# A change to a kernel

A Trainium2 kernel in raw Bass. Each change is traced through the code before it is run; then its result is given, and at the end why.

## The inputs

From the reference program:

~~~python
D_MODEL = 1024
BATCH = 1
SEQ = 1024
DEPTH = 1
MLA_HEADS = 8
QK_NOPE = 64
QK_ROPE = 32
V_HEAD = 64
Q_LORA = 256
KV_LORA = 128
ROPE_THETA = 10000.0
Q_BLOCK = 128
MLA_WIDTH = MLA_HEADS * V_HEAD
RWKV_HEADS = 8
RWKV_HEAD = 64
RWKV_WIDTH = RWKV_HEADS * RWKV_HEAD
DECAY_LORA = 64
A_LORA = 64
GATE_LORA = 128
GN_EPS = 64e-5
N_BRANCHES = 2
MIX_WIDTH = MLA_WIDTH + RWKV_WIDTH
FFN_HIDDEN = 2816
CONV_WIDTH = 3
NORM_EPS = 1e-6
MLA_COLS = Q_LORA + KV_LORA + QK_ROPE
RWKV_COLS = 3 * RWKV_WIDTH + A_LORA + 2 * DECAY_LORA + 2 * GATE_LORA
GATE_COLS = N_BRANCHES * D_MODEL
IN_COLS = MLA_COLS + RWKV_COLS + GATE_COLS
GLA_HEADS = 4
GLA_DK = 64
GLA_DV = 128
GLA_QK_WIDTH = GLA_HEADS * GLA_DK
GLA_WIDTH = GLA_HEADS * GLA_DV
GATE_RANK = 16
GATE_NORMALIZER = 16.0
CHUNK = 64
CONV_WIDTH_2 = D_MODEL // 2
CONV_GROUPS = 8
CONV_K = 3
MIX_WIDTH_2 = GLA_WIDTH + CONV_WIDTH_2
D_FF = int(math.ceil(8 * D_MODEL / 3 / 256) * 256)
COL_Q = GLA_QK_WIDTH
COL_K = GLA_QK_WIDTH
def setup_inputs(seed=0):
    out = dict(first_inputs(seed))
    for name, value in second_inputs(seed + 1).items():
        if name != "x":
            out[name + "_2"] = value
    return out
def setup_inputs(seed=0):
    import zlib
    import numpy as np
    out = dict(_drawn_inputs(seed))
    spreads = {}
    factors = {'q_a_norm_g': 8.0,
     'kv_a_norm_g': 8.0,
     'qn_norm_g': 8.0,
     'qr_norm_g': 8.0,
     'kn_norm_g': 8.0,
     'kr_norm_g': 8.0,
     'w2': 57.617,
     'ln_x_b': 14.53,
     'ffn_conv_b': 4.086,
     'b_gate_2': 8.0,
     'gla_norm_g_2': 24.45,
     'norm2_g_2': 5.06,
     'norm_f_g_2': 8.028,
     'a0': 6.959,
     'k_k': 5.621,
     'k_a': 5.123,
     'ln_x_g': 5.934,
     'norm_ffn_g': 2.739}
    for name, (base, spread) in spreads.items():
        noise = np.random.default_rng([zlib.crc32(name.encode()), seed]).standard_normal(out[name].shape)
        drawn = base * np.exp(spread * noise) if base else spread * noise
        out[name] = __import__('jax').numpy.asarray(drawn.astype(out[name].dtype))
    for name, factor in factors.items():
        out[name] = (out[name] * factor).astype(out[name].dtype)
    return out
~~~

## The kernel

This version passes the check below. Parts that the changes do not touch are left out, as marked.

~~~python
from contextlib import ExitStack
import math
import numpy as np
import concourse.bass as bass
from concourse import mybir
F32 = mybir.dt.float32
FR = mybir.dt.float32r
I32 = mybir.dt.int32
ACT = mybir.ActivationFunctionType
ALU = mybir.AluOpType
AX = mybir.AxisListType
P = 128
# ... lines 13 to 15 left out
FF = 2816
NF = FF // P
# ... lines 18 to 26 left out
def const_table():
# ... lines 28 to 31 left out
    one, two = (r // 16) == (g // 16), (r // 32) == (g // 32)
    half = (p // 64) == (f // 64)
# ... lines 34 to 51 left out
class Plan:
    def __init__(self, nc, ctx):
        self.nc, self.ctx = nc, ctx
        self.sems, self.value, self.frees, self.place, self.before, self.ends = {}, {}, {}, {}, {}, {}
# ... lines 56 to 65 left out
    def at(self, name, *key):
        if self.counting:
            return None, 1
        name, key = self.same.get((name, key), (name, key))
        return self.sems[name], self.value[name, key]
# ... lines 71 to 97 left out
        self.plan, self.e, self.name, self.seen, self.now = plan, e, name, {}, None
    def wait_ge(self, sem, value):
        if sem is not None and self.seen.get(id(sem), 0) < value:
            self.seen[id(sem)] = value
            self.e.wait_ge(sem, value)
    def sig(self, name, *key, frees=None):
        self.now = (name, key)
        if frees is not None and self.plan.counting:
            self.plan.frees.setdefault(frees, []).append(self.now)
        return self.plan.mark(name, key, 1)
    def also(self, name, *key):
        self.plan.same[name, key] = self.now
    def close(self, *label):
        self.plan.ends[label] = self.now
# ... lines 112 to 168 left out
def program(nc, a, out):
    ctx = ExitStack()
    with ctx:
        plan = Plan(nc, ctx)
        at, end, dma = plan.at, plan.end, plan.dma
# ... lines 174 to 206 left out
        TO, FSTB = region(room, "TO", 12288, FR), region(room, "FST", 2048)
# ... lines 208 to 210 left out
        ps = ctx.enter_context(nc.psum_tensor("ps", [P, 8, 512], F32))
# ... lines 212 to 241 left out
        def take(pe, *key, n=1, banks=BANKS):
            b = plan.next_place(banks, key, n)[1]
            for tok in plan.releases(key):
                pe.wait_ge(*tok)
            return b
        def bank(*key):
            return plan.place.get(key, BANKS[0])[1]
# ... lines 249 to 269 left out
        def cp(e, o, x):
            return e.e.activation(o, x, ACT.Copy)
        def tt(e, o, x, y, op):
            return e.e.tensor_tensor(o, x, y, op)
# ... lines 274 to 331 left out
        def norm1_ve(ve):
            ve.e.memset(sm(8, 1), 1.0).then_inc(*ve.sig("ve_norm1", "one"))
# ... lines 334 to 364 left out
        def norm1_ae(ae):
            ae.wait_ge(*at("ve_norm1", "one"))
            ae.e.activation(sm(8, 1), sm(8, 1), ACT.Sqrt).then_inc(*ae.sig("ae_norm1", "table"))
            def high(t):
                for h in range(2):
                    ae.wait_ge(*at("ve_norm1", "ht", t, h))
                    cp(ae, HH3[:, 4 * h:4 * h + 4, t * P:(t + 1) * P], v3(NT1[h], 4)).then_inc(*ae.sig("ae_norm1", "hi", t, h))
            def weights(i):
                g = slice(4 * i, 4 * i + 4)
                ae.wait_ge(*at(f"dma_wm{i}", 0))
                cp(ae, WMH3[:, g, :], WM3[:, g, :]).then_inc(*ae.sig("ae_norm1", "wm", i))
# ... lines 376 to 397 left out
        def projected(ae, t):
            ae.wait_ge(*at("pe_mla", "mc", t))
            cp(ae, MC3[:, t, :], ps[:, bank("mc", t), 0:416]).then_inc(*ae.sig("ae_mla", "mc", t, frees=("mc", t)))
# ... lines 401 to 406 left out
        def first_hi(ae, s):
# ... lines 408 to 410 left out
            cp(ae, HI[s % 2], wtile(*FIRST[s])).then_inc(*ae.sig("ae_first", s))
# ... lines 412 to 514 left out
        def mla_ve(ve):
# ... lines 516 to 573 left out
            for h in range(8):
                for n, dst in enumerate((HQT[h % 3], HKT[h % 3])):
# ... lines 576 to 578 left out
                    ve.e.tensor_copy(dst[:, 0:512], ps[0:96, bank("hT", h, n, 0), :]).then_inc(
# ... lines 580 to 602 left out
        def mla_ae(ae):
# ... lines 604 to 611 left out
            for t in range(NT):
                for hh in range(2):
                    ae.wait_ge(*at("pe_mla", "q", t, hh))
                    cp(ae, Q3[:, t, hh * 384:(hh + 1) * 384], ps[:, bank("q", t, hh), 0:384]).then_inc(
# ... lines 616 to 627 left out
            for h in range(8):
                if h == 1:
                    gates_ae(ae, 17, 18)
                for n, dst in enumerate((HQT[h % 3], HKT[h % 3])):
# ... lines 632 to 634 left out
                    cp(ae, dst[:, 512:1024], ps[0:96, bank("hT", h, n, 1), :]).then_inc(
# ... lines 636 to 673 left out
        UL = [AR[:, 12288 + 1024 * i:13312 + 1024 * i] for i in range(4)]
# ... lines 675 to 698 left out
        def shift_ae(ae):
            mla_over(ae)
            for ft in range(16):
# ... lines 702 to 704 left out
                for h in range(2):
                    ae.wait_ge(*at("pe_rw", "proj", ft, h))
                    cp(ae, RAW[s][0:n, 1 + 512 * h:513 + 512 * h], ps[0:n, bank("rw", ft, h), :]).then_inc(
                        *ae.sig("ae_rw", "raw", ft, h, frees=("rw", ft, h)))
                first_hi(ae, 11 + ft)
                ae.wait_ge(*at("ae_rw", "raw", ft, 1))
# ... lines 711 to 713 left out
                if 1 <= ft < 13:
                    for g in range(2):
# ... lines 716 to 722 left out
                        cp(ae, u, v3(ps[:, bank("uT", ft - 1, g), :], 4)).then_inc(
                            *ae.sig("ae_rw", "uT", ft - 1, g, frees=("uT", ft - 1, g)))
                if ft >= 12:
# ... lines 726 to 728 left out
                    ae.e.activation(ul, ul, ACT.Tanh if ft < 14 else ACT.Sigmoid).then_inc(*ae.sig("ae_rw", "ul", ft))
        def shift_ve(ve):
# ... lines 731 to 738 left out
            for ft in range(16):
# ... lines 740 to 743 left out
                dst = U2[s] if ft < 12 else UL[ft - 12]
# ... lines 745 to 771 left out
        def shift_sp(sp):
            mla_over(sp)
            for i, (dst, src) in enumerate(((KKB, a["k_k"][0:1, :]), (KAB, a["k_a"][0:1, :]), (RKB, a["r_k"][0:1, :]),
                             (A0B, a["a0"][0:1, :]), (W0F, a["w0"][0:1, :]), (W0B, a["w0"][1:2, :]))):
                sp.e.dma_start(dst, row(src)).then_inc(*dma("dma_rows", i))
# ... lines 777 to 813 left out
        def prep_ae(ae):
            ae.wait_ge(*at("ve_rw", "rn", NT - 1))
            ae.e.activation(RN, RN, ACT.Sqrt).then_inc(*ae.sig("ae_rw", "rn"))
            for t in range(NT):
                for nm, _, _, _, _, j in LORA:
                    ae.wait_ge(*at("ve_rw", "lora", t, nm))
                    ae.e.activation(WB[t % 2][j], WB[t % 2][j], ACT.Sigmoid).then_inc(*ae.sig("ae_rw", "sig", t, nm))
# ... lines 821 to 929 left out
        def skip(*_):
            pass
# ... lines 932 to 987 left out
        def att_ae(ae):
# ... lines 989 to 996 left out
            def transp(i):
                for g in range(2):
# ... lines 999 to 1004 left out
                    cp(ae, apt(i)[:, 512 * g:512 * g + 512], ps[:, bank("pT", i, g), :]).then_inc(
                        *ae.sig("ae_att", "pT", i, g, frees=("pT", i, g)))
            def pv(m):
# ... lines 1008 to 1011 left out
                cp(ae, AOT[h % 2][:, q * P:(q + 1) * P], ps[:, bank("pv", m), 0:P]).then_inc(
# ... lines 1013 to 1025 left out
        ROWS = slice(0, 64), slice(64, 128)
# ... lines 1027 to 1074 left out
        def scan_sp(sp, d):
            c = SC[d]
            def load(i):
                t = tile_of(d, i)
                for dst, j in ((c.sg, 5 + d), (c.r, 0), (c.k2, 1), (c.kkn, 3)):
                    sp.e.dma_start(dst, rw_d[t, j]).then_inc(*dma(f"dma_ld{d}", i, j))
# ... lines 1081 to 1099 left out
        def scan_pe(pe, d):
            c, PEs, VEs, AEs, GEs = SC[d], f"pe_s{d}", f"ve_s{d}", f"ae_s{d}", f"ge_s{d}"
            src, dst = ROWS[d], ROWS[1 - d]
# ... lines 1103 to 1273 left out
        def scan_ve(ve, d):
            c, PEs, VEs, AEs, GEs = SC[d], f"pe_s{d}", f"ve_s{d}", f"ae_s{d}", f"ge_s{d}"
            src, dst = ROWS[d], ROWS[1 - d]
# ... lines 1277 to 1294 left out
            ve.e.memset(c.TT[dst, :, src], 0.0).then_inc(*ve.sig(VEs, "TT0"))
# ... lines 1296 to 1313 left out
            for i in range(8):
# ... lines 1315 to 1325 left out
                for u in range(2):
# ... lines 1327 to 1356 left out
                    tt(ve, c.TT[dst, :, dst], v3(ps[dst, b, 0:256], 4), c.X2[dst, 1], ALU.add).then_inc(
# ... lines 1358 to 1363 left out
                    ve.e.tensor_copy(c.TT[src, :, dst], v3(ps[src, bank(PEs, "B", i, u), 0:256], 4)).then_inc(*done("B", i, u))
# ... lines 1365 to 1379 left out
        def scan_ae(ae, d):
            c, PEs, VEs, AEs, GEs = SC[d], f"pe_s{d}", f"ve_s{d}", f"ae_s{d}", f"ge_s{d}"
            src, dst = ROWS[d], ROWS[1 - d]
            def copy(o, x, nm, i, u):
                ae.wait_ge(*at(PEs, nm, i, u))
                cp(ae, o, x).then_inc(*ae.sig(AEs, nm, i, u, frees=(PEs, nm, i, u)))
# ... lines 1386 to 1396 left out
            for i in range(8):
                ae.wait_ge(*at(PEs, "T", i, 1))
                cp(ae, c.ART[:, :, 1, :], hv(bank(PEs, "T", i, 1))).then_inc(*ae.sig(AEs, "T", i, 1, frees=(PEs, "T", i, 1)))
                yield
                ae.wait_ge(*at(PEs, "T", i, 3))
                cp(ae, c.KT, hv(bank(PEs, "T", i, 3))).then_inc(*ae.sig(AEs, "T", i, 3, frees=(PEs, "T", i, 3)))
# ... lines 1403 to 1481 left out
        def half(h):
            return slice(512 * h, 512 * h + 512)
# ... lines 1484 to 1688 left out
        def outb_ae(ae, sp):
            for h in range(2):
                for n in range(8):
# ... lines 1692 to 1694 left out
                    cp(ae, HL3[:, n, half(h)], mix(n, half(h))).then_inc(*ae.sig("ae_mix", "hi", h, n))
# ... lines 1696 to 1721 left out
        class Split:
            def __init__(self, one):
                self.one_of, self.made, self.used = one, 0, 0
            def one(self):
                if self.made < len(todo):
                    self.one_of(self.made)
                    self.made += 1
            def take(self):
                if self.made == self.used:
                    self.one()
                self.used += 1
                return self.used - 1
            def next(self):
                i = self.take()
                self.one()
                return i
            def skip(self, n):
                assert self.made == self.used
                self.made, self.used = self.made + n, self.used + n
# ... lines 1741 to 1747 left out
        def split_ae(ae):
            def one(i):
                ae.wait_ge(*(loaded_w("split", i) if i else at("dma_wfirst", 0)))
                if i - first["tok2"] in (0, 1):
                    ae.wait_ge(*at("pe_f1", "dn", 69 if i == first["tok2"] else 75))
                elif i >= 2:
                    ae.wait_ge(*at("pe_split", i - 2))
                cp(ae, whi(i), whole(i)).then_inc(*ae.sig("ae_split", i))
            return Split(one)
        def split_ve(ve):
            def one(i):
                ve.wait_ge(*at("ae_split", i))
                tt(ve, wlo(i), whole(i), whi(i).bitcast(F32), ALU.subtract).then_inc(
                    *ve.sig("ve_split", i, frees=("w", "split", i) if i else None))
# ... lines 1762 to 1766 left out
        def norm_pe(pe, nm, banks):
            def half_(t, h):
# ... lines 1769 to 1772 left out
                x.then_inc(*pe.sig("pe_" + nm, t, h))
# ... lines 1774 to 1776 left out
        def norm_ve(ve, nm, gain, over, kept=False):
            def rows(t):
                ss = sm(t, 1)
                ve.wait_ge(*at("ae_" + nm, "sq", t))
                ts(ve, ss, ss, 1.0 / D, EPS, ALU.mult, ALU.add).then_inc(*ve.sig("ve_" + nm, "ms", t))
                ve.wait_ge(*at("ae_" + nm, "rms", t))
# ... lines 1783 to 1785 left out
            def rest(t, h):
                hi, lo = [z[:, 4 * h:4 * h + 4, t * P:(t + 1) * P] for z in (HH3, HL3)]
                ve.wait_ge(*at("ae_" + nm, "hi", t, h))
                tt(ve, lo, normal(t, h, kept), hi.bitcast(F32), ALU.subtract).then_inc(*ve.sig("ve_" + nm, "lo", t, h))
            def half_(t, h):
# ... lines 1791 to 1796 left out
                ve.wait_ge(*at("pe_" + nm, t, h))
# ... lines 1798 to 1806 left out
        def norm_ae(ae, nm, row_ready, over, kept=False):
            def rows(t):
# ... lines 1809 to 1812 left out
                if t >= 2:
                    ae.wait_ge(*at("pe_" + nm, t - 2, 1))
                ae.e.activation(NTMP[t % 2], xt(t), ACT.Square, accum_out=ss).then_inc(*ae.sig("ae_" + nm, "sq", t))
                ae.wait_ge(*at("ve_" + nm, "ms", t))
                ae.e.activation(ss, ss, ACT.Sqrt).then_inc(*ae.sig("ae_" + nm, "rms", t))
            def half_(t, h):
                ae.wait_ge(*at("ve_" + nm, "t", t, h))
                cp(ae, HH3[:, 4 * h:4 * h + 4, t * P:(t + 1) * P], normal(t, h, kept)).then_inc(
                    *ae.sig("ae_" + nm, "hi", t, h))
# ... lines 1822 to 1836 left out
        def sums_ge(ge, nm):
            for j in range(4):
                k1, k2 = [v3(xt(j), 8)[:, 4 * h:4 * h + 4, :] for h in range(2)]
                l1, l2 = [v3(xt(j + 4), 8)[:, 4 * h:4 * h + 4, :] for h in range(2)]
                ge.wait_ge(*at("ve_" + nm, "lo", j + 4, 1))
                tt(ge, k1, l1, k1, ALU.subtract).then_inc(*ge.sig("ge_" + nm, "T", 1, j))
                ge.wait_ge(*at("ge_" + nm, "T", 1, j))
                tt(ge, l1, l2, l1, ALU.subtract).then_inc(*ge.sig("ge_" + nm, "T", 3, j))
                ge.wait_ge(*at("ge_" + nm, "T", 3, j))
                tt(ge, l2, l2, k1, ALU.subtract).then_inc(*ge.sig("ge_" + nm, "T", 2, j))
# ... lines 1847 to 1852 stand in the diff
            ve.wait_ge(*at("ae_" + nm, "T", i, j))
            tt(ve, token_part(i, 1)[:, :, j * P:(j + 1) * P], token_sum(i, j),
               token_part(i, 0)[:, :, j * P:(j + 1) * P].bitcast(F32), ALU.subtract).then_inc(*ve.sig("ve_" + nm, "T", i, j))
        def feat_pe(pe, sp, nm, key, h_ready, ncol=P, step=8, banks=BANKS, final=False):
            i = sp.take() if final else sp.next()
            wh, wl = v3(whi(i), 8), v3(wlo(i), 8)
            for h in range(2):
# ... lines 1860 to 1863 left out
                for k in range(8):
                    mm(pe, o, wh[:, k, :], HL3[:, k, half(h)], k == 0, False)
                    mm(pe, o, wl[:, k, :], HH3[:, k, half(h)], False, False)
                    x = mm(pe, o, wh[:, k, :], HH3[:, k, half(h)], False, k == 7)
                    if k == 7 and h == 0:
                        x.then_inc(*pe.sig("pe_" + nm, *key, h))
                    elif k == 7:
                        x.then_inc(*pe.sig("pe_split", i))
                        pe.also("pe_" + nm, *key, h)
                    if k % step == step - 1:
                        yield
        def tok_pe(pe, sp, bk, nm, nk, ncols, ah3, al3, a_ready, evac, from_norm=False, banks=MAIN, also=None):
            for tg in range(2):
                if from_norm:
                    bk.need(tg)
                for nh in range(ncols):
                    bs = []
                    for q in range(nk // 2):
                        i = sp.next()
# ... lines 1883 to 1886 left out
                        for n in range(8):
# ... lines 1888 to 1902 left out
                            elif k == nk - 1:
                                x.then_inc(*pe.sig("pe_" + nm, tg * 4 + j, nh))
# ... lines 1905 to 1910 left out
        def tok_steps(sp, bk, nk, ncols, evac, from_norm=False):
# ... lines 1912 to 1923 left out
        def add_rows(ve, bk, nm, x_ready):
            def evac(t, nh):
                z = X[:, t * D + nh * 512:t * D + nh * 512 + 512]
                ve.wait_ge(*at("pe_" + nm, t, nh))
# ... lines 1928 to 1939 left out
        RAWF = [W1[:, 0:1026], W1[:, 1026:2052]]
        F0 = 2
        FIRST2 = [FSTB[:, 1024 * f:1024 * f + 1024] for f in range(2)]
# ... lines 1943 to 1946 left out
        LEAD = 3
# ... lines 1948 to 1981 left out
        def part_hi(ae, f_, n):
            f, p = SEQ[n]
            nm, i = "f" + f_, first[f_] + 2 * f
            if n < 4:
                ae.wait_ge(*at("pe_split", first[f_] + 2 * F0 - 2 + slot(n) // 2))
            else:
                ae.wait_ge(*at("pe_" + nm, "it", n - 4))
            if p in (1, 2):
                ae.wait_ge(*loaded_w("split", i))
            elif p == 4:
                ae.wait_ge(*loaded_w("split", i + 1))
            else:
                ae.wait_ge(*at("ge_" + nm, "S", f, p))
            cp(ae, part_slot(f_, n)[0], whole_part(f_, f, p)).then_inc(*ae.sig("ae_" + nm, "it", n))
        def part_lo(ve, f_, n):
            f, p = SEQ[n]
            nm = "f" + f_
            hi, lo = part_slot(f_, n)
            ve.wait_ge(*at("ae_" + nm, "it", n))
            tt(ve, lo, whole_part(f_, f, p), hi.bitcast(F32), ALU.subtract).then_inc(
                *ve.sig("ve_" + nm, "it", n, frees=("w", "split", first[f_] + 2 * f + (p == 4)) if p in (3, 4) else None))
        def ffn_ge(ge, f_, start_label):
# ... lines 2004 to 2029 left out
            def hidden(f):
                if f >= F0:
                    ge.wait_ge(*at("ve_" + nm, "silu", f))
                    ge.wait_ge(*at("ve_" + nm, "c22", f))
                    ge.wait_ge(*at("ae_" + nm, "c21", f))
                    tt(ge, UP[f % 3], UP[f % 3], GP[f % 2], ALU.mult).then_inc(*ge.sig("ge_" + nm, "h", f))
                    ge.wait_ge(*at("ge_" + nm, "h", f))
                else:
                    ge.wait_ge(*at("ve_" + nm, "up", f, 1))
                k = f // 2
                x, y, _ = pair(k)
                if f % 2:
                    ge.e.dma_start(a["h_d"][k][:, 512:1536], y).then_inc(*dma("dma_st1", f_, k))
                else:
                    ge.e.dma_start(a["h_d"][k][:, 0:512], x[:, 0:512]).then_inc(*dma("dma_st0", f_, k))
# ... lines 2045 to 2054 left out
                hs(3, k, z[:, 1024:1536], x[:, 0:512], x[:, 512:1024], ALU.subtract)
            def last_sums(k):
                x, y, z = pair(k)
                hs(1, k, z[:, 0:512], x[:, 512:1024], y[:, 512:1024], ALU.add)
                ge.wait_ge(*at("ge_" + nm, "hs", 3, k))
                hs(2, k, z[:, 512:1024], y[:, 512:1024], z[:, 1024:1536], ALU.subtract)
                ge.wait_ge(*at("ge_" + nm, "hs", 2, k))
                hs(4, k, z[:, 1536:2048], y[:, 0:512], z[:, 512:1024], ALU.subtract)
# ... lines 2063 to 2076 stand in the diff
                    last_sums((f - 2) // 2)
            hidden(NF - 2)
            first_sum(NF // 2 - 1)
            hidden(NF - 1)
            last_sums(NF // 2 - 1)
            for i in (3, 4):
                for k in range(NF // 2):
                    weight_sum(ge, f_, i, k)
        DOWN = [(p, k) for p in (1, 2, 3, 6, 5, 7, 4) for k in range(NF // 2)]
# ... lines 2086 to 2093 left out
        QUARTER = {"11": WIDE[0:11], "12": WIDE[11:22], "22": WIDE[22:32] + [AB[:, 9728:10240]],
                   "21": [AB[:, 4096 + 512 * k:4608 + 512 * k] for k in range(NF // 2)]}
# ... lines 2096 to 2101 left out
        QSEM = tuple(f"dma_gt{i}" for i in range(4)) + tuple(f"dma_of{i}" for i in range(4, 8))
# ... lines 2103 to 2115 left out
        def down_hi(ae, f_, n):
            nm, (p, k) = "f" + f_, DOWN[n]
            o = down_slot(f_, n)
            if n < 4:
                ae.wait_ge(*at("pe_" + nm, "it", (PLACE[NF - 1, 6], len(SEQ) - 3, len(SEQ) - 2, len(SEQ) - 1)[n]))
            elif n == 73:
                ae.wait_ge(*at("dma_uv0", f_, NF // 2 - 1))
            else:
                ae.wait_ge(*at("pe_" + nm, "dn", n - 4))
            ae.wait_ge(*at(f"dma_of{n % 4}", f_, n))
            cp(ae, o[0], hraw(n)).then_inc(*ae.sig("ae_" + nm, "dh", n))
# ... lines 2127 to 2130 left out
            cp(ae, o[2], quarter(OF_PRODUCT[p], k)).then_inc(*ae.sig("ae_" + nm, "dw", n))
        def down_lo(ve, f_, n):
            nm, (p, k) = "f" + f_, DOWN[n]
            o = down_slot(f_, n)
            ve.wait_ge(*at("ae_" + nm, "dh", n))
            tt(ve, o[1], hraw(n), o[0].bitcast(F32), ALU.subtract).then_inc(*ve.sig("ve_" + nm, "dh", n))
            ve.wait_ge(*at("ae_" + nm, "dw", n))
# ... lines 2138 to 2163 left out
        def down_add(ve, f_, p, which):
            nm, letter = "f" + f_, "b" if p in (2, 3, 5) else "a"
            th, nh = ADDS[p][which]
            for j in range(4):
                t = 4 * th + j
                ve.wait_ge(*at("pe_" + nm, "dn", DAT[p, NF // 2 - 1], j))
# ... lines 2170 to 2183 left out
        def ffn_sp(sp, f_, then):
            i0, nm = first[f_], "f" + f_
            weights_sp(sp, i0, i0 + 44)
            def weight(m):
# ... lines 2188 to 2190 left out
                if q == "11":
                    sp.wait_ge(*at("pe_" + nm, "it", PLACE[NF - 1, 1 if k < 8 else 2]))
                else:
                    sp.wait_ge(*at("pe_" + nm, "it", len(SEQ) - 1))
# ... lines 2195 to 2197 left out
            def hidden(n):
                p, k = DOWN[n]
                if n >= 4:
                    sp.wait_ge(*at("ve_" + nm, "dh", n - 4))
                else:
                    sp.wait_ge(*at("pe_" + nm, "it", PLACE[NF - 1, 6]))
                sp.wait_ge(*stored_part(f_, p, k))
                c = 512 * HCOL[p]
                sp.e.dma_start(hraw(n), a["h_d"][k][:, c:c + 512]).then_inc(*dma(f"dma_of{n % 4}", f_, n))
# ... lines 2207 to 2211 left out
            for n in range(len(DOWN) - 4):
# ... lines 2213 to 2216 left out
                if n in XLOADS:
                    t = XLOADS[n]
                    ffn_half_over(sp, f_)
                    for name in ("dma_st0", "dma_st1", "dma_uv0"):
                        sp.wait_ge(*at(name, f_, NF // 2 - 1))
# ... lines 2222 to 2226 left out
        def ffn_pe(pe, sp, bk, f_, h_ready, then, start_label):
# ... lines 2228 to 2230 left out
            for x, i in enumerate(ws):
# ... lines 2232 to 2236 left out
                for k in range(8):
                    mm(pe, o, wh[:, k, :], HL3[:, k, half(0)], k == 0, False)
                    mm(pe, o, wl[:, k, :], HH3[:, k, half(0)], False, False)
                    m = mm(pe, o, wh[:, k, :], HH3[:, k, half(0)], False, k == 7)
                    if k == 7:
                        m.then_inc(*pe.sig("pe_" + nm, 0, x, 0))
# ... lines 2243 to 2246 left out
            for g in range(2):
                pe.wait_ge(*at("ae_" + start_label, "hi", NT - 1, g))
                for x, i in enumerate(ws):
                    wh, wl = v3(whi(i), 8), v3(wlo(i), 8)
                    for k in range(4 * g, 4 * g + 4):
                        mm(pe, second[x], wl[:, k, :], HH3[:, k, half(1)], k == 0, False)
                        mm(pe, second[x], wh[:, k, :], HH3[:, k, half(1)], False, False)
                        if k % 2:
                            bk.step()
            for g in range(2):
                pe.wait_ge(*at("ve_" + start_label, "lo", NT - 1, g))
                for x, i in enumerate(ws):
                    wh = v3(whi(i), 8)
                    for k in range(4 * g, 4 * g + 4):
                        m = mm(pe, second[x], wh[:, k, :], HL3[:, k, half(1)], False, k == 7)
# ... lines 2262 to 2269 stand in the diff
                for x in range(2):
                    for _ in feat_pe(pe, sp, nm, (1, x), h_ready, banks=others, final=x == 1):
                        pass
            sp.skip(2 * (NF - F0))
            def moving(p, part):
                if p in (1, 2):
                    return (HH3, HL3)[part][:, 4 * (p - 1):4 * p, half(0)]
# ... lines 2277 to 2288 stand in the diff
                else:
                    b = bank(nm, "a", f)
                    pe.wait_ge(*at("ae_" + nm, {6: "z1", 7: "z2", 4: "z3"}[p], f))
                if f == F0 and p >= 4:
                    pe.wait_ge(*at("ve_" + start_label, "T", {4: 4, 5: 1, 6: 2, 7: 3}[p], 3))
                for k in range(4):
                    mm(pe, ps[:, b, :], wh[:, k, :], ml[:, k, :], k == 0 and p in (1, 2, 5), False, lax=True)
                    mm(pe, ps[:, b, :], wl[:, k, :], mh[:, k, :], False, False, lax=True)
                    x = mm(pe, ps[:, b, :], wh[:, k, :], mh[:, k, :], False, k == 3, lax=True)
                x.then_inc(*pe.sig("pe_" + nm, "it", n))
            pe.close("half" + f_, "pe")
            then(pe)
            down_pe(pe, bk, f_)
        def down_pe(pe, bk, f_):
            nm = "f" + f_
            late = [("ps", bank(nm, x, NF - 1)) for x in "bac"]
            main = sorted(MAIN, key=lambda b: late.index(b) if b in late else -1)
            banks = {"a": main[0:4], "b": sorted(main[4:6] + list(SIDE), key=lambda b: late.index(b) if b in late else -1)}
            def product(n, j):
# ... lines 2308 to 2318 left out
                x = mm(pe, o, hh[:, js], wh, False, k == NF // 2 - 1, lax=True)
                if j == 3:
                    x.then_inc(*pe.sig("pe_" + nm, "dn", n))
                    if k == NF // 2 - 1:
                        pe.also("pe_" + nm, "dn", n, j)
                elif k == NF // 2 - 1:
                    x.then_inc(*pe.sig("pe_" + nm, "dn", n, j))
# ... lines 2326 to 2345 left out
        def down_steps(sp, bk, f_, split, sums, add, tail):
            for n in range(len(DOWN)):
                if n + LEAD < len(DOWN):
                    split(n + LEAD)
                sums(n)
                next(tail, None)
# ... lines 2352 to 2357 left out
                if n == 73:
                    sp.one()
# ... lines 2360 to 2364 left out
        def ffn_over(e, f_):
            for g in ("pe", "ve", "ae", "ge"):
                e.wait_ge(*end("ffn" + f_, g))
        def first_steps(sp, bk):
            sp.take()
            sp.take()
            for h in range(2):
# ... lines 2372 to 2412 stand in the diff
                    ae.wait_ge(*at("ve_" + nm, "conv", f))
                    ae.e.activation(x, g, ACT.Sigmoid).then_inc(*ae.sig("ae_" + nm, "sig", f))
                else:
                    ae.wait_ge(*at("ve_" + nm, "c12", f))
                    if f >= F0 + 2:
                        ae.wait_ge(*at("ge_" + nm, "h", f - 2))
                    ae.e.activation(g, x, ACT.Sigmoid).then_inc(*ae.sig("ae_" + nm, "sig", f))
            for n, (f, p) in enumerate(SEQ):
                if n + LEAD < len(SEQ):
# ... lines 2422 to 2427 stand in the diff
                        sigmoid(f - 2)
                    ae.wait_ge(*at("pe_" + nm, "it", n))
                    if f > F0:
                        ae.wait_ge(*at("ve_" + nm, "c11", f - 1))
                    cp(ae, Z1, b).then_inc(*ae.sig("ae_" + nm, "z1", f))
                elif p == 6:
                    ae.wait_ge(*at("pe_" + nm, "it", n))
                    if f >= F0 + 2:
                        ae.wait_ge(*at("ve_" + nm, "c12", f - 2))
                    elif f == F0:
                        for i in (2, 3, 4):
                            ae.wait_ge(*at("ve_" + start_label, "T", i, 3))
                    cp(ae, Z2[f % 2], b).then_inc(*ae.sig("ae_" + nm, "z2", f))
                elif p == 7:
                    ae.wait_ge(*at("pe_" + nm, "it", n))
                    if f > F0:
                        ae.wait_ge(*at("ve_" + nm, "c22", f - 1))
                    cp(ae, Z3, b).then_inc(*ae.sig("ae_" + nm, "z3", f))
                elif p == 4:
                    ae.wait_ge(*at("pe_" + nm, "it", n))
                    up_free(ae, f_, f, start_label)
                    cp(ae, UP[f % 3][:, 0:512], b).then_inc(*ae.sig("ae_" + nm, "c21", f, frees=(nm, "a", f)))
            def rest():
                sigmoid(NF - 2)
# ... lines 2452 to 2454 left out
                sigmoid(NF - 1)
                ae.close("half" + f_, "ae")
                ae.e.activation(sm(8, 1), sm(8, 1), ACT.Sqrt).then_inc(*ae.sig("ae_" + nm, "table"))
            then(ae)
            down_steps(sp, bk, f_, lambda n: down_hi(ae, f_, n), skip, lambda p, which: (4 + j for j in range(4)), rest())
        def ffn_ve(ve, sp, bk, f_, then, start_label):
            conv, nm = f_ == "1", "f" + f_
# ... lines 2462 to 2465 left out
            if conv:
                for i, x in enumerate(RAWF):
# ... lines 2468 to 2470 left out
            def conv1(f, raw, dst):
                ts(ve, dst, raw[:, 1:1025], pc["cw1"][:, f:f + 1], pc["cb"][:, f:f + 1], ALU.mult,
                   ALU.add).then_inc(*ve.sig("ve_" + nm, "c1", f))
            def conv0(f, raw, dst):
                ve.wait_ge(*at("ve_" + nm, "c1", f))
                stt(ve, dst, raw[:, 0:1024], pc["cw0"][:, f:f + 1], dst, ALU.mult,
                    ALU.add).then_inc(*ve.sig("ve_" + nm, "c0", f))
            def conv2(f, raw, dst):
# ... lines 2479 to 2520 stand in the diff
                tt(ve, g, g, RAWF[f % 2][:, 1:1025], ALU.mult).then_inc(*ve.sig("ve_" + nm, "silu", f))
            for n, (f, p) in enumerate(SEQ):
                if n + LEAD < len(SEQ):
# ... lines 2524 to 2529 stand in the diff
                    if f >= 2:
                        ve.wait_ge(*(at("ve_" + nm, "silu", f - 2) if f >= F0 + 2 else at("ve_" + nm, "up", f - 2, 1)))
                    tt(ve, RAWF[f % 2][:, 1:513], ps[:, bank(nm, "b", f), :], Z1, ALU.add).then_inc(
                        *ve.sig("ve_" + nm, "c11", f, frees=(nm, "b", f)))
                elif p == 3:
                    ve.wait_ge(*at("pe_" + nm, "it", n))
                    ve.wait_ge(*at("ae_" + nm, "z2", f))
                    tt(ve, RAWF[f % 2][:, 513:1025], ps[:, bank(nm, "c", f), :], Z2[f % 2], ALU.add).then_inc(
                        *ve.sig("ve_" + nm, "c12", f, frees=(nm, "c", f)))
                elif p == 4 and F0 + 1 <= f < NF - 1:
                    silu(f - 1)
                elif p == 6 and conv and f > F0:
                    ve.wait_ge(*at("ve_" + nm, "c12", f - 1))
                    if f - 1 >= F0 + 2:
                        ve.wait_ge(*at("ge_" + nm, "h", f - 3))
                    conv1(f - 1, RAWF[(f - 1) % 2], GP[(f - 1) % 2])
                elif p == 5 and conv and f > F0:
                    conv0(f - 1, RAWF[(f - 1) % 2], GP[(f - 1) % 2])
                elif p == 7:
                    ve.wait_ge(*at("pe_" + nm, "it", n))
                    ve.wait_ge(*at("ae_" + nm, "z3", f))
# ... lines 2551 to 2553 left out
                    if conv and f > F0:
                        conv2(f - 1, RAWF[(f - 1) % 2], GP[(f - 1) % 2])
            def rest():
                f = NF - 1
                if conv:
# ... lines 2559 to 2603 left out
        def proj2_ae(ae, sp, bk):
            def evac(t, nh):
# ... lines 2606 to 2608 left out
                if nh < 2:
                    cp(ae, (QK3, V23)[nh][:, t, :], ps[:, bank("tok2", t, nh), :]).then_inc(
                        *ae.sig("ae_tok2", t, nh, frees=("tok2", t, nh)))
                else:
# ... lines 2613 to 2616 left out
                    ae.e.activation(GP3[:, t, :], ps[:, bank("tok2", t, nh), :], ACT.Sigmoid).then_inc(*ae.sig("ae_tok2", t, nh))
# ... lines 2618 to 2630 left out
        def proj2_ve(ve, sp, bk):
# ... lines 2632 to 2643 left out
            for h in range(2):
                ve.wait_ge(*at("pe_pa", h))
                ve.e.tensor_copy(PA[0:16, half(h)], ps[0:16, bank("pa", h), :]).then_inc(*ve.sig("ve_pa", h, frees=("pa", h)))
# ... lines 2647 to 2687 left out
        def conv_ae(ae, sp):
            def after(j, n):
                if n == 0:
                    for h in range(2):
# ... lines 2692 to 2694 left out
                        cp(ae, CC[:, half(h)], ps[:, bank("cv", j, 0, h), :]).then_inc(
                            *ae.sig("ae_cv", j, h, frees=("cv", j, 0, h)))
            return conv_steps(sp, after)
        def conv_ve(ve, sp):
# ... lines 2699 to 2702 left out
            def after(j, n):
                dst = OC3[:, j, :]
                if n == 1:
# ... lines 2706 to 2715 left out
                    ts(ve, dst, UC[:, 2:1026], pc["gw2"][:, j:j + 1], None, ALU.mult, None).then_inc(*ve.sig("ve_cv", "c2", j))
                    ve.wait_ge(*at("ve_cv", "c2", j))
                    stt(ve, dst, UC[:, 1:1025], pc["gw1"][:, j:j + 1], dst, ALU.mult, ALU.add).then_inc(*ve.sig("ve_cv", "c1", j))
                    ve.wait_ge(*at("ve_cv", "c1", j))
                    stt(ve, dst, UC[:, 0:1024], pc["gw0"][:, j:j + 1], dst, ALU.mult, ALU.add).then_inc(*ve.sig("ve_cv", "c0", j))
                if n == 2:
                    ve.wait_ge(*at("ve_cv", "c0", j))
                    for h in range(2):
                        ve.wait_ge(*at("pe_cv", j, 2, h))
                        tt(ve, dst[:, half(h)], dst[:, half(h)], ps[:, bank("cv", j, 2, h), :], ALU.mult).then_inc(
# ... lines 2726 to 2786 left out
        def gla_ae(ae):
            x_over(ae)
            for t in range(NT):
# ... lines 2790 to 2805 left out
                cp(ae, QKT, ps[:, bank("gT", t), :]).then_inc(*ae.sig("ae_gla", "T", t, frees=("gT", t)))
# ... lines 2807 to 2814 left out
                cp(ae, og, ps[:, bank("gO", t), :]).then_inc(*ae.sig("ae_gla", "O", t, frees=("gO", t)))
# ... lines 2816 to 2902 left out
        def cat_ae(ae, h):
            ae.wait_ge(*end("gla", "pe"))
            for t in range(4 * h, 4 * h + 4):
                ae.wait_ge(*at("pe_cat", t))
                cp(ae, HH3[:, 0:4, t * P:(t + 1) * P], v3(ps[:, bank("ogT", t), :], 4)).then_inc(*ae.sig("ae_cat", t))
            ae.wait_ge(*at("ve_cv", "o", 3, 1))
            cp(ae, HH3[:, 4:8, half(h)], OC3[:, :, half(h)]).then_inc(*ae.sig("ae_cat", "c", h))
# ... lines 2910 to 2957 left out
        def ffn_half_over(e, f_):
            for g in ("pe", "ve", "ae"):
                e.wait_ge(*end("half" + f_, g))
# ... lines 2961 to 2965 left out
        def n1_over(e):
            ffn_half_over(e, "1")
            e.wait_ge(*at("ve_f1", "dn", DAT[7, NF // 2 - 1]))
            e.wait_ge(*at("ge_f1", "T", 4, NF // 2 - 1))
        def tensor_program(pe):
# ... lines 2971 to 2986 left out
            conv = conv_pe(pe, sp)
# ... lines 2988 to 3177 left out
~~~

## The check

Each version is built for the chip and then run in the instruction-level simulator with its race detector on. The run must end, and the outputs must be finite and agree with the reference within bounds. A version can fail by a data race, a semaphore race, a deadlock, NaN or inf, wrong values, a read of memory that it has not written, or a refusal by the build. The simulator fills memory that was never written with NaN and refuses most reads of bytes that still belong to an earlier tile. The race detector takes semaphore waits and drains, with what follows from them, as order. Queue order serves between TensorE's matmuls and transposes, except in the row-tile case below; on another engine it does not order a compute instruction's write after an earlier compute instruction's read, whatever the distance. It also counts as data races, when nothing orders them, two engines on one PSUM bank and 32-partition quadrant, reads included; two matmuls from different row tiles of one tiling mode into one bank and quadrant; and two Pool instructions in which different Q7 cores both read or both write the same 16 partitions, the cores being counted from each operand's start partition. A wait on an engine's compute instruction covers its earlier compute instructions. Most reads of SBUF or PSUM bytes last written under another tensor's name are refused, padding included.

## Change 1, to the kernel above

~~~diff
--- before.py
+++ after.py
@@ -1847,6 +1847,8 @@
                 ge.wait_ge(*at("ge_" + nm, "T", 2, j))
                 tt(ge, k2, k2, l2, ALU.subtract).then_inc(*ge.sig("ge_" + nm, "T", 4, j))
         def sum_hi(ae, nm, i, j):
+            if i == 1:
+                ae.wait_ge(*at("pe_f" + ("1" if nm == "nf" else "2"), F0 - 1, 1, 1))
             ae.wait_ge(*at("ge_" + nm, "T", i, j))
             cp(ae, token_part(i, 0)[:, :, j * P:(j + 1) * P], token_sum(i, j)).then_inc(*ae.sig("ae_" + nm, "T", i, j))
         def sum_lo(ve, nm, i, j):
@@ -2063,14 +2065,15 @@
                 ge.wait_ge(*at("ge_" + nm, "hs", 4, k))
                 ge.e.dma_start(a["h_d"][k][:, 1536:3584], z).then_inc(*dma("dma_uv0", f_, k))
             sums3(F0)
-            for f in range(F0):
-                hidden(f)
             for f in range(F0, NF):
                 sum4(f)
                 if f - 2 >= F0:
                     hidden(f - 2)
                 if f + 1 < NF:
                     sums3(f + 1)
+                if f == F0:
+                    hidden(0)
+                    hidden(1)
                 if f % 2 == 0:
                     first_sum((f - 2) // 2)
                 if f == F0 or f % 2 and f > F0 + 1:
@@ -2262,8 +2265,7 @@
                     if g:
                         m.then_inc(*pe.sig("pe_split", i))
                         pe.also("pe_" + nm, 0, x, 1)
-            if F0 == 2:
-                sp.one()
+            sp.one()
             mine = [plan.place[nm, 0, x, h] for x in range(2) for h in range(2)]
             others = tuple(b for b in BANKS if b not in mine)
             if F0 == 2:
@@ -2277,12 +2279,13 @@
                 if p == 3:
                     return (HH3, HL3)[part][:, 4:8, half(1)]
                 return token_part({4: 4, 5: 1, 6: 2, 7: 3}[p], part)
+            early = tuple(plan.place[nm, t, x, h] for x in range(2) for t in range(2) for h in range(2))
             for n, (f, p) in enumerate(SEQ):
                 wh, wl = [v3(z, 4) for z in part_slot(f_, n)]
                 mh, ml = moving(p, 0), moving(p, 1)
                 pe.wait_ge(*at("ve_" + nm, "it", n))
                 if p in (1, 2, 5):
-                    b = take(pe, nm, "abc"[(1, 2, 5).index(p)], f)
+                    b = take(pe, nm, "abc"[(1, 2, 5).index(p)], f, banks=early)
                 elif p == 3:
                     b = bank(nm, "c", f)
                     pe.wait_ge(*at("ve_" + nm, "c22", f))
@@ -2372,41 +2375,39 @@
                 bk.need(h)
                 for _ in range(8):
                     bk.step()
-            if F0 == 2:
-                sp.one()
         def ffn_ae(ae, sp, bk, f_, then, start_label):
             conv, nm = f_ == "1", "f" + f_
             first_steps(sp, bk)
             for g in ("pe", "ve", "ae", "ge"):
                 ae.wait_ge(*end(start_label, g))
             ae.wait_ge(*normed(start_label, 1))
-            for f in range(F0):
-                if f:
-                    sp.next()
-                    sp.take()
-                for j in range(4 // F0 * f, 4 // F0 * (f + 1)):
-                    for i in (2, 3, 4):
-                        sum_hi(ae, start_label, i, j)
-                s, dst = f % 2, FIRST2[f]
-                if conv:
-                    for h in range(2):
-                        ae.wait_ge(*at("pe_" + nm, f, 0, h))
-                        cp(ae, RAWF[s][:, 1 + 512 * h:513 + 512 * h], ps[:, bank(nm, f, 0, h), :]).then_inc(
+            def gate_tile(f):
+                for h in range(2):
+                    ae.wait_ge(*at("pe_" + nm, f, 0, h))
+                    x = ps[:, bank(nm, f, 0, h), :]
+                    if conv:
+                        cp(ae, RAWF[f][:, 1 + 512 * h:513 + 512 * h], x).then_inc(
                             *ae.sig("ae_" + nm, "raw", f, h, frees=(nm, f, 0, h)))
-                    ae.wait_ge(*at("ve_" + nm, "conv", f))
-                    ae.e.activation(RAWF[s][:, 1:1025], dst, ACT.Sigmoid).then_inc(*ae.sig("ae_" + nm, "sig", f))
-                else:
-                    for h in range(2):
-                        ae.wait_ge(*at("pe_" + nm, f, 0, h))
-                        ae.e.activation(RAWF[s][:, half(h)], ps[:, bank(nm, f, 0, h), :],
-                                        ACT.Sigmoid).then_inc(*ae.sig("ae_" + nm, "sig", f, h))
+                    else:
+                        ae.e.activation(RAWF[f][:, half(h)], x, ACT.Sigmoid).then_inc(*ae.sig("ae_" + nm, "sig", f, h))
+            def token_his(j):
+                for i in (2, 3, 4):
+                    sum_hi(ae, start_label, i, j)
+            token_his(0)
+            sp.one()
+            gate_tile(0)
+            token_his(1)
+            sp.next()
+            sp.take()
+            token_his(2)
+            token_his(3)
             sp.skip(2 * (NF - F0))
-            for n in range(LEAD):
-                if n == 2:
-                    ae.wait_ge(*at("pe_" + nm, F0 - 1, 1, 1))
-                    for j in range(4):
-                        sum_hi(ae, start_label, 1, j)
-                part_hi(ae, f_, n)
+            part_hi(ae, f_, 0)
+            gate_tile(1)
+            part_hi(ae, f_, 1)
+            part_hi(ae, f_, 2)
+            for j in range(4):
+                sum_hi(ae, start_label, 1, j)
             def sigmoid(f):
                 x, g = RAWF[f % 2][:, 1:1025], GP[f % 2]
                 if conv:
@@ -2422,6 +2423,10 @@
                     part_hi(ae, f_, n + LEAD)
                 else:
                     down_hi(ae, f_, n + LEAD - len(SEQ))
+                if conv and n in (1, 5):
+                    f1 = n // 5
+                    ae.wait_ge(*at("ve_" + nm, "conv", f1))
+                    ae.e.activation(RAWF[f1][:, 1:1025], FIRST2[f1], ACT.Sigmoid).then_inc(*ae.sig("ae_" + nm, "sig", f1))
                 b = ps[:, bank(nm, "a", f), :]
                 if p == 1:
                     if f >= F0 + 2:
@@ -2479,42 +2484,45 @@
                 ve.wait_ge(*at("ve_" + nm, "c0", f))
                 stt(ve, dst, raw[:, 2:1026], pc["cw2"][:, f:f + 1], dst, ALU.mult,
                     ALU.add).then_inc(*ve.sig("ve_" + nm, "conv", f))
-            for f in range(F0):
-                if f:
-                    sp.next()
-                    sp.take()
-                for j in range(4 // F0 * f, 4 // F0 * (f + 1)):
-                    for i in (2, 3, 4):
-                        sum_lo(ve, start_label, i, j)
-                s, dst = f % 2, FIRST2[f]
-                raw = RAWF[s]
-                if conv:
+            def token_los(j):
+                for i in (2, 3, 4):
+                    sum_lo(ve, start_label, i, j)
+            token_los(0)
+            sp.one()
+            token_los(1)
+            sp.next()
+            sp.take()
+            token_los(2)
+            token_los(3)
+            sp.skip(2 * (NF - F0))
+            for n in range(LEAD):
+                part_lo(ve, f_, n)
+            for j in range(4):
+                sum_lo(ve, start_label, 1, j)
+            def first_tiles(n):
+                f = n >= 2
+                raw, dst = RAWF[f], FIRST2[f]
+                if conv and n in (0, 2):
                     ve.wait_ge(*at("ae_" + nm, "raw", f, 1))
                     conv1(f, raw, dst)
+                if conv and n in (0, 3):
                     conv0(f, raw, dst)
+                if conv and n in (0, 4):
                     conv2(f, raw, dst)
+                if conv and n in (1, 5):
                     ve.wait_ge(*at("ae_" + nm, "sig", f))
                     tt(ve, dst, dst, raw[:, 1:1025], ALU.mult).then_inc(*ve.sig("ve_" + nm, "silu", f))
                     ve.wait_ge(*at("ve_" + nm, "silu", f))
+                if n in (1, 5):
                     for h in range(2):
+                        if not conv:
+                            ve.wait_ge(*at("ae_" + nm, "sig", f, h))
+                            tt(ve, dst[:, half(h)], raw[:, half(h)], ps[:, bank(nm, f, 0, h), :], ALU.mult).then_inc(
+                                *ve.sig("ve_" + nm, "silu", f, h, frees=(nm, f, 0, h)))
+                            ve.wait_ge(*at("ve_" + nm, "silu", f, h))
                         ve.wait_ge(*at("pe_" + nm, f, 1, h))
                         tt(ve, dst[:, half(h)], dst[:, half(h)], ps[:, bank(nm, f, 1, h), :], ALU.mult).then_inc(
                             *ve.sig("ve_" + nm, "up", f, h, frees=(nm, f, 1, h)))
-                else:
-                    for h in range(2):
-                        ve.wait_ge(*at("ae_" + nm, "sig", f, h))
-                        tt(ve, dst[:, half(h)], raw[:, half(h)], ps[:, bank(nm, f, 0, h), :], ALU.mult).then_inc(
-                            *ve.sig("ve_" + nm, "silu", f, h, frees=(nm, f, 0, h)))
-                        ve.wait_ge(*at("ve_" + nm, "silu", f, h))
-                        ve.wait_ge(*at("pe_" + nm, f, 1, h))
-                        tt(ve, dst[:, half(h)], dst[:, half(h)], ps[:, bank(nm, f, 1, h), :], ALU.mult).then_inc(
-                            *ve.sig("ve_" + nm, "up", f, h, frees=(nm, f, 1, h)))
-            sp.skip(2 * (NF - F0))
-            for n in range(LEAD):
-                if n == 2:
-                    for j in range(4):
-                        sum_lo(ve, start_label, 1, j)
-                part_lo(ve, f_, n)
             def silu(f):
                 g = GP[f % 2]
                 ve.wait_ge(*at("ae_" + nm, "sig", f))
@@ -2524,6 +2532,8 @@
                     part_lo(ve, f_, n + LEAD)
                 else:
                     down_lo(ve, f_, n + LEAD - len(SEQ))
+                if n < 6:
+                    first_tiles(n)
                 if p == 2:
                     ve.wait_ge(*at("pe_" + nm, "it", n))
                     ve.wait_ge(*at("ae_" + nm, "z1", f))
~~~

### Trace

1. The hunks in order.
 - `sum_hi`: for i == 1, AE waits for `pe_f*` (F0-1, 1, 1).
 - `ffn_ge`: `hidden(0)` and `hidden(1)` move behind `sum4(2)` and `sums3(3)`. They touch `h_d` and the `dma_st*` semaphores.
 - `ffn_pe`: `sp.one()` becomes unconditional. The three product banks a, b, c are taken from `early`, an eight-bank tuple, and no longer from `BANKS`.
 - `first_steps`: its `sp.one()` is removed.
 - `ffn_ae`: `gate_tile(0)` and `gate_tile(1)` are spread between token sums and part splits. The conv sigmoids move to n = 1 and n = 5 of the SEQ loop.
 - `ffn_ve`: token lows and the three first part lows come first. The element work on hidden tiles 0 and 1 moves into `first_tiles(n)` for n = 0 to 5 (RAWF, FIRST2, PSUM banks of tiles 0 and 1).

2. Split counters. Do AE and VE still make and use splits in step? `first_steps` takes twice: made 2, used 2. `sp.one()`: made 3. `sp.next()`: used 3, made 4. `sp.take()`: used 4. `skip` asserts `self.made == self.used`, 4 == 4. VE performs the same sequence. AE's split of index i waits for `pe_split` i - 2, signalled by the matmuls of tile 0, which do not need the later AE work. Closed by the assert.

3. `sum_hi` with i == 1. Does the AE wait for (1, 1, 1) block anything PE needs first? Tile 1 on PE needs splits first+2 and first+3, both made before `part_hi(0)`. `gate_tile(1)` needs (1, 0, h), also tile-1 work. `token_his` for i = 2, 3, 4 carries no new wait. Closes.

4. RAWF in the conv case. Tile 0: AE `raw` writes RAWF[0]. VE at n = 0 runs conv1, conv0 and conv2 with their chained waits. AE at n = 1 waits for `conv` 0 and writes RAWF[0][:, 1:1025]. VE at n = 1 waits for `sig` 0, multiplies, and signals `up` 0. The next writer is c11 of f = 2, behind `at("ve_" + nm, "up", f - 2, 1)`, issued after `first_tiles(1)` because the call stands above `if p == 2`. Tile 1: conv pieces at n = 2, 3, 4 and sigmoid at n = 5 on both sides. c11 of f = 3 waits for `up` 1, 1. Closes by that wait.

5. `f = n >= 2` is a bool. `True` hashes as 1, so the keys (nm, 1, ...) match, and `RAWF[True]` is RAWF[1]. The slice `True:2` has integer meaning. Nothing printed rejects it.

6. GE. `hidden(0)` waits for `up` 0, 1 (VE n = 1); `hidden(1)` waits for `up` 1, 1 (VE n = 5). Before reaching `first_tiles(5)`, VE needs `part_lo` up to n = 8. Those up to n = 8 are products of f = 2 and f = 3. Any sums of f = 3 from `sums3(3)` are issued above `hidden(0)`; `sum4(2)` precedes as well. The bodies of `sums3` and `sum4` are left out. No cycle shows here.

7. SEQ order for f = 2. The list is left out, but its uses constrain it. Products 1, 6, 7, 4 share bank a: 7 is copied as z3, then 4 as c21. Product 5 starts bank c. Product 3 reuses c after `pe.wait_ge(*at("ve_" + nm, "c22", f))`, and VE makes c22 in the branch `p == 7`, from Z3. VE runs conv1 at p = 6, conv0 (which waits for `c1`) at 5, conv2 at 7. So 6, 5, 7 stand in that order, with 3 and 4 behind 7. A consistent order is 1, 2, 6, 5, 7, 3, 4 at n = 0 to 6. Product 5 then stands at n = 3, and with tiles contiguous it cannot stand later than n = 3.

8. `early` by position. The comprehension has x outermost: [0] gate 0 h0, [1] gate 0 h1, [2] gate 1 h0, [3] gate 1 h1, [4] up 0 h0, [5] up 0 h1, [6] up 1 h0, [7] up 1 h1. `mine` has four banks and `others` the rest, so all eight are covered. `next_place` is left out. Replacing `BANKS` by another ordering of the same eight banks has effect only if it goes through the tuple in order. Read that way, f = 2 takes a = [0], b = [1], c = [2], and f = 3 takes a = [3], b = [4], c = [5].

9. Conv ffn with that placement. Gate banks are freed by AE `raw` in `gate_tile(0)` and `gate_tile(1)`, both before the AE SEQ loop. Thus n = 0, 1 and 3 and a of f = 3 find them released. b of f = 3 needs `up` 0, 0 from VE n = 1, and c of f = 3 needs `up` 0, 1. The next ones need `up` 1 from VE n = 5. All earlier than the taker. Conv closes.

10. Non-conv ffn (f_ "2"). AE's sigmoid reads the gate bank but releases nothing. The release is VE's `*ve.sig("ve_" + nm, "silu", f, h, frees=(nm, f, 0, h))`, inside `if n in (1, 5)`. Gate 0 is released at n = 1, gate 1 only at n = 5. First takes: n = 0, a on gate 0 h0 needs `silu` 0, 0. VE at n = 1 first runs `part_lo(4)`, which waits for AE `part_hi(4)`, and that waits by `ae.wait_ge(*at("pe_" + nm, "it", n - 4))` for PE `it` 0. PE `it` 0 comes after `take(a)`, which waits for `silu` 0, 0. Is this already a cycle?

11. Test of step 10. In VE the loop body issues `part_lo(f_, n + LEAD)` above `if n < 6: first_tiles(n)`. With LEAD = 3, n = 1 gives `part_lo(4)`. In AE `part_hi(4)` takes the `else` branch and waits for `it` 0. PE cannot signal `it` 0 until bank a is released, and [0] is released only by VE's instruction behind `part_lo(4)`. The chain is closed: PE item 0 → VE `silu` 0, 0 → VE `part_lo(4)` → AE `part_hi(4)` → PE item 0. The engines take their instructions in program order, so nothing passes the blocked wait.

12. Does it depend on the order within `early`? Bank a of f = 2 is taken at n = 0 from eight banks, all holding tiles 0 and 1. In the non-conv case every release (`silu` or `up`, tile 0 or 1) is issued at VE n = 1 or n = 5. Whichever bank the allocator picks, the first release lies behind `part_lo(4)`. For n = 0 the cycle is therefore independent of the rotation. Before the change the releases preceded the SEQ loop on VE. In the conv case `raw` releases gate banks ahead of the loop, provided the first bank is a gate one.

13. Escape check. `take` does `for tok in plan.releases(key): pe.wait_ge(*tok)`, so the reused bank is waited for. The frees for gate and up keys are exactly those printed. If `releases` did not make PE wait, the matmul would overwrite an unread bank instead, a race. Could the second ffn be conv too? `conv = f_ == "1"`, and `sum_hi` names "2" for the other label, so the non-conv path is built.

14. Weighing. AE and VE bookkeeping, RAWF reuse and the GE move close. The fault is the release of the non-conv PSUM banks behind VE's `part_lo(4)`, needed by PE's first take of the SEQ loop. It is met on every schedule. The unseen line that could alter this is the body of the allocator. The forecast is a deadlock in the second feed-forward.

Verdict before the run: it deadlocks (chance of passing: 7 in 100).

### Result

The version deadlocked.

~~~text
DeadlockException: Deadlock detected!
simulate(): machine quiescent with 44 timeline(s) still parked — deadlock:
  core 0 I-18065: parked on SemWait { wait: SyncWait { sync_type: semaphore, id: 142, ant_name: Some("ve_f2"), wait_mode: sem_ge_imm, wait_value: Some(6), wait_reg: None }, receive_overhead_ns: 29 }
  core 0 I-18083: p
~~~

## Trying a fix

Steps 10 and 11 found it. Message, cut after `I-18083`: by printed signals, `ve_f2` at 6 is `silu` 0, 0, behind `part_lo(4)` at 5. Tile 1's release, behind `part_lo(7)`, repeats the slip. Non-conv releases must precede the part lows whose products take those banks.

~~~diff
--- before.py
+++ after.py
@@ -2501,5 +2501,5 @@
                 sum_lo(ve, start_label, 1, j)
             def first_tiles(n):
-                f = n >= 2
+                f = n >= (2 if conv else 1)
                 raw, dst = RAWF[f], FIRST2[f]
                 if conv and n in (0, 2):
@@ -2514,5 +2514,5 @@
                     tt(ve, dst, dst, raw[:, 1:1025], ALU.mult).then_inc(*ve.sig("ve_" + nm, "silu", f))
                     ve.wait_ge(*at("ve_" + nm, "silu", f))
-                if n in (1, 5):
+                if n in ((1, 5) if conv else (0, 1)):
                     for h in range(2):
                         if not conv:
~~~

Tile 0 is now released behind `part_lo(3)`, which needs only hidden-tile splits, and tile 1 behind `part_lo(4)`, which needs only product 0. The first take then waits for `silu` 0, 0 as signal 5, and every later take finds its release issued. Both RAWF halves are still read before c11. The conv schedule is untouched. The remaining risk is a race or placement fault in the second feed-forward that the deadlock hid; it seems small. Chance of passing: 85 in 100.

The patched version passed the check.

The run confirms that releasing tile 0 at n = 0 and tile 1 at n = 1 removes the deadlock; it was not run on a chip. It is a cure that gives up the n = 5 placement in the non-conv case. Tile 1's slip rests on the left-out SEQ and `next_place`, and was not tested alone. Both "needs only" claims are false: `part_hi` also waits for `loaded_w` or `at("ge_" + nm, "S", f, p)`. The sentence that the releases must precede "the part lows whose products take those banks" is false as well: the passing version keeps `part_lo(0)` to `part_lo(3)` ahead of tile 0's release. Of the part lows, only those from four places behind the product that takes the bank wait for that product, through `part_hi`, and must stand behind the release.

## Why change 1 failed

The deciding rule comes from the code: a wait may not stand ahead, in one engine's program, of the increment that it depends on. Before the change VE released, in the non-conv case, all eight banks of tiles 0 and 1 ahead of its first part low. The Trainium skill's page on debugging hangs names unsatisfiable waits as a cause, so a chip would hang too.

The trace in hindsight. Steps 10 and 11 decided it. The result agrees with step 8's reading that bank a of f = 2 is gate 0, half 0; a release by `silu` 0, 1 would come two signals later. Step 7 inferred the order of SEQ, and steps 8 and 9 rested on the left-out `next_place`; step 12 showed that the cycle did not depend on it. The patched version settles in the simulator the bool index of step 5 and the left-out sum bodies of step 6, since both remain there.

To carry over. When work that frees a PSUM bank moves into a software-pipelined loop, check for each variant that the release stands ahead, in its engine's program, of every wait that depends, directly or through other engines, on the bank's first new user.
